# A change to a kernel

A Trainium2 kernel in raw Bass. Each change is traced through the code before it is run; then its result is given, and at the end why.

## The inputs

From the reference program:

~~~python
D_MODEL = 1024
BATCH = 1
SEQ = 256
DEPTH = 2
GRID_W = 64
CTX_LEN = 256
HEAD_DIM = 64
N_Q_HEADS = 12
N_KV_HEADS = 4
Q_PER_KV = N_Q_HEADS // N_KV_HEADS
ATTN_WIDTH = N_Q_HEADS * HEAD_DIM
KV_WIDTH = N_KV_HEADS * HEAD_DIM
N_FOURIER_GROUPS = 4
FOURIER_GROUP_DIM = 64
FOURIER_WIDTH = N_FOURIER_GROUPS * FOURIER_GROUP_DIM
MIX_WIDTH = ATTN_WIDTH + FOURIER_WIDTH
EVEN_IN_WIDTH = ATTN_WIDTH + 2 * KV_WIDTH + FOURIER_WIDTH
EVEN_SPLITS = (ATTN_WIDTH, ATTN_WIDTH + KV_WIDTH, ATTN_WIDTH + 2 * KV_WIDTH)
CONV_WIDTH = D_MODEL
CONV_K = 3
D_FF = 2816
N_EXPERTS = 8
TOP_K = 2
D_EXPERT = 3584
Q_BLOCK = 128
ROPE_THETA = 10000.0
ROPE_AXIS_DIM = HEAD_DIM // 2
NORM_EPS = 1e-6
N_EVEN = (DEPTH + 1) // 2
N_ODD = DEPTH // 2
kernel_name = 'hybrid_fourier_gqa_shortconv_moe_dit'
_drawn_inputs = setup_inputs
def setup_inputs(seed: int = 0) -> dict:
    key = jax.random.key(seed)
    ks = jax.random.split(key, 21)
    D = D_MODEL
    f32 = jnp.float32
    return {
        'x': jax.random.normal(ks[0], (BATCH, SEQ, D), f32),
        'c': jax.random.normal(ks[1], (BATCH, D), f32),
        'ctx': jax.random.normal(ks[2], (BATCH, CTX_LEN, D), f32),
        'c_ctx': jax.random.normal(ks[3], (D,), f32),
        'ada_w': _normal(ks[4], (DEPTH, D, 6 * D), D),
        'ada_b': 0.02 * jax.random.normal(ks[5], (DEPTH, 6 * D), f32),
        'norm_w': 1.0 + 0.05 * jax.random.normal(ks[6], (DEPTH, 4, D), f32),
        'e_w_in': _normal(ks[7], (N_EVEN, D, EVEN_IN_WIDTH), D),
        'e_q_gain': 1.0 + 0.05 * jax.random.normal(ks[8], (N_EVEN, HEAD_DIM), f32),
        'e_k_gain': 1.0 + 0.05 * jax.random.normal(ks[9], (N_EVEN, HEAD_DIM), f32),
        'e_w_out': _normal(ks[10], (N_EVEN, MIX_WIDTH, D), MIX_WIDTH),
        'e_ffn_gate': _normal(ks[11], (N_EVEN, D, D_FF), D),
        'e_ffn_up': _normal(ks[12], (N_EVEN, D, D_FF), D),
        'e_ffn_down': _normal(ks[13], (N_EVEN, D_FF, D), D_FF),
        'o_w_in': _normal(ks[14], (N_ODD, D, 3 * CONV_WIDTH), D),
        'o_conv_w': _normal(ks[15], (N_ODD, CONV_K, CONV_WIDTH), CONV_K),
        'o_w_out': _normal(ks[16], (N_ODD, CONV_WIDTH, D), CONV_WIDTH),
        'o_router': _normal(ks[17], (N_ODD, D, N_EXPERTS), D),
        'o_exp_gate': _normal(ks[18], (N_ODD, N_EXPERTS, D, D_EXPERT), D),
        'o_exp_up': _normal(ks[19], (N_ODD, N_EXPERTS, D, D_EXPERT), D),
        'o_exp_down': _normal(ks[20], (N_ODD, N_EXPERTS, D_EXPERT, D), D_EXPERT),
    }
def setup_inputs(seed=0):
    import zlib
    import numpy as np
    out = dict(_drawn_inputs(seed))
    spreads = {}
    factors = {'e_q_gain': 3.7, 'e_k_gain': 2.891}
    for name, (base, spread) in spreads.items():
        noise = np.random.default_rng([zlib.crc32(name.encode()), seed]).standard_normal(out[name].shape)
        drawn = base * np.exp(spread * noise) if base else spread * noise
        out[name] = jnp.asarray(drawn.astype(out[name].dtype))
    for name, factor in factors.items():
        out[name] = (out[name] * factor).astype(out[name].dtype)
    return out
~~~

## The kernel

This version passes the check below. Parts that the changes do not touch are left out, as marked.

~~~python
from contextlib import ExitStack
import numpy as np
import concourse.bass as bass
from concourse import mybir
P = 128
D = 1024
KD = D // P
SEQ = 256
TB = SEQ // P
CTX = 256
NKB = (SEQ + CTX) // P
HD = 64
# ... lines 13 to 17 left out
D_FF = 2816
NF = D_FF // P
E = 8
DE = 3584
NFE = DE // P
EPS = 1e-6
SCALE = HD ** -0.5
# ... lines 25 to 35 stand in the diff
ALU = mybir.AluOpType
ACT = mybir.ActivationFunctionType
AX = mybir.AxisListType.X
ADA1_FROM = 3
def stream_order():
    order = [("mod", j) for j in range(4)] + [("win", j) for j in range(3)]
    ada0 = [("ada0", s, h) for s in range(4) for h in range(2)]
# ... lines 43 to 52 left out
    return order
ORDER = stream_order()
AT = {what: n for n, what in enumerate(ORDER)}
BASE = len(ORDER)
GU_UNITS = NFE // 2
PER_EXPERT = GU_UNITS + NFE // 4
UNITS = BASE + E * PER_EXPERT
# ... lines 60 to 66 stand in the diff
        def sb(name, shape, dt=F32):
            return ctx.enter_context(nc.sbuf_tensor(name, shape, dt))
        def sem(name):
            return ctx.enter_context(nc.semaphore(name))
        ring = sb("ring", [P, RING, UNIT])
        x = sb("x", [P, TB, D])
        hT = sb("hT", [P, KD, SEQ])
        xn = sb("xn", [P, TB, D])
        aT = sb("aT", [P, NFE * SEQ])
        hTe = sb("hTe", [P, KD, SEQ])
        acc = sb("acc", [P, 6 * D])
        gg = sb("gg", [P, 2, D])
        vec = sb("vec", [P, V_END])
        cst = sb("cst", [P, C_END])
        silu_c = sb("silu_c", [P, KD, 2])
        ab = sb("ab", [P, 5, 2, KD])
        mods0 = sb("mods0", [P, 2, KD, 2])
# ... lines 84 to 93 stand in the diff
        mod_part = xn[:, :, :].rearrange("p b (h n) -> p (b h) n", h=2)
        qT = hTe[:, 0:PAIRS, :]
        mixT = hT
        q_tok = aT[:, 0:1536].rearrange("p (b n) -> p b n", b=TB)
        k_tok = aT[:, 1536:2560].rearrange("p (b n) -> p b n", b=NKB)
        probs = aT[:, 0:2048].rearrange("p (r n) -> p r n", r=4)
        probsT = aT[:, 3584:5632].rearrange("p (r n) -> p r n", r=4)
        v_tok = aT[:, 2560:3584].rearrange("p (b n) -> p b n", b=NKB)
        f_tok = aT[:, 3584:4096].rearrange("p (b n) -> p b n", b=TB)
        dftL = aT[:, 4096:5120].rearrange("p (b n) -> p b n", b=TB)
        dftD = aT[:, 5120:5376].rearrange("p (b n) -> p b n", b=2)
        roped = aT[:, 5376:5888]
        rope_t = aT[:, 5888:6400].rearrange("p (w c b n) -> p w c b n", w=2, c=2, b=TB)
        gain_t = aT[:, 6400:6656].rearrange("p (w c n) -> p w c n", w=2, c=2)
        rotated = aT[:, 6656:7168]
        fA = [roped, rotated]
        red_rows = rotated
        gated = hTe[:, 0:4, :]
        gated_e = hT[:, 0:4, :].rearrange("p (r k) t -> p r k t", r=2)
        aT_e = aT[:, :].rearrange("p (u b n) -> p u b n", b=2, n=256)
        conv_in = hTe[:, :, :].rearrange("p k t -> p (k t)")[:, 0:2 * (SEQ + 2)].rearrange("p (r n) -> p r n", r=2)
        conv_c = hTe[:, 4:6, :]
# ... lines 116 to 121 stand in the diff
        iota, before = acc[:, 5632:5888], acc[:, 5888:6016]
        def small(a, n, w):
            return acc[:, 6016 + a:6016 + a + 2 * n].rearrange("p (b e) -> p b e", b=TB)[:, :, 0:w]
        logit, tmp8, first, second, chosen = (small(16 * i, 8, 8) for i in range(5))
        slot_of, weight_of = small(80, 9, 9), small(98, 9, 9)
        landed = [sem(f"landed{s}") for s in range(RING)]
        used = [sem(f"used{s}") for s in range(RING)]
        small_in, x_in_s, ctx_in_s, tables_in = sem("small_in"), sem("x_in"), sem("ctx_in"), sem("tables_in")
        rows_in, bias_in, late_in = sem("rows_in"), sem("bias_in"), sem("late_in")
        acc_zero, tables_ok, psum_zero, eps_ok = sem("acc_zero"), sem("tables_ok"), sem("psum_zero"), sem("eps_ok")
        silu_ok, mod_sums, mod_ok = sem("silu_ok"), sem("mod_sums"), sem("mod_ok")
        dchain, achain, pchain = sem("dve_chain"), sem("act_chain"), sem("pool_chain")
        root, xn_ok, xT_ok, x_ok = sem("root"), sem("xn_ok"), sem("xT_ok"), sem("x_ok")
        hT_act, hT_dve, raw_act, raw_dve = sem("hT_act"), sem("hT_dve"), sem("raw_act"), sem("raw_dve")
        proj, square, ssum, qk_root = sem("proj"), sem("square"), sem("ssum"), sem("qk_root")
        head_ok, v_ok = sem("head_ok"), sem("v_ok")
        kT_ps, kT_ok, fA_ps, fA_ok, qT_ps, qT_ok, f_ps, f_ok = (
            sem(n) for n in ("kT_ps", "kT_ok", "fA_ps", "fA_ok", "qT_ps", "qT_ok", "f_ps", "f_ok"))
        score, negmax, prob, probT_ps, probT_ok, pv, o_ok = (
            sem(n) for n in ("score", "negmax", "prob", "probT_ps", "probT_ok", "pv", "o_ok"))
        y_ps, kz_zero, norm_p, mod_rows, mod_part_ok = (
            sem(n) for n in ("y_ps", "kz_zero", "norm_p", "mod_rows", "mod_part_ok"))
        red_ps, red_ok, rows_ok, ada_acc = sem("red_ps"), sem("red_ok"), sem("rows_ok"), sem("ada_acc")
        gu_ps, silu_out, a_ok = sem("gu_ps"), sem("silu_out"), sem("a_ok")
        c_out, z_ok, conv_ps = sem("c_out"), sem("z_ok"), sem("conv_ps")
        logit_ps, exp_in, exp_out, chosen_ok, rank_ps, width_ok = (
            sem(n) for n in ("logit_ps", "exp_in", "exp_out", "chosen_ok", "rank_ps", "width_ok"))
        sel_ok, selw_ok, gather_ps, hTe_act, hTe_dve = (
            sem(n) for n in ("sel_ok", "selw_ok", "gather_ps", "hTe_act", "hTe_dve"))
# ... lines 151 to 156 stand in the diff
        def wait_landed(eng, what):
            n = AT[what]
            eng.wait_ge(landed[n % RING], 16 * (n // RING + 1))
        def used_up(ins, what):
            ins.then_inc(used[AT[what] % RING], 1)
        def pre_stat(norm, b):
            c = 4 * (TB * norm + b)
# ... lines 164 to 168 left out
        hstat = sb("hstat", [P, 3, 40])
        att = sb("att", [P, 3, TB * NQ])
        rt = sb("rt", [P, 8, TB])
# ... lines 172 to 178 left out
        def _(sp):
            sp.dma_start(vec[:, :], vecs).then_inc(small_in, 16)
            sp.dma_start(cst[:, :], consts).then_inc(small_in, 16)
# ... lines 182 to 185 left out
            with sp.Fori(1, UNITS // RING) as lap:
                for s in range(RING):
                    sp.wait_ge(used[s], lap)
                    sp.dma_start(ring[:, s, :], stream[lap * RING + s, :, :]).then_inc(landed[s], 16)
            for s in range(UNITS % RING):
                sp.wait_ge(used[s], UNITS // RING)
                sp.dma_start(ring[:, s, :], stream[UNITS - UNITS % RING + s, :, :]).then_inc(landed[s], 16)
        @block.gpsimd
        def _(pool):
            pool.memset(acc[:, 0:4096], 0.0).then_inc(pchain, 1)
# ... lines 196 to 198 left out
            pool.dma_start(gain_t.rearrange("p w c n -> p (w c n)"), gains.to_broadcast([P, 256])).then_inc(tables_in, 16)
            pool.wait_ge(pchain, 1)
            pool.dma_start(acc[0:1, 0:4096], ada_b[0:1, 2048:6144]).then_inc(bias_in, 16)
            for i in range(2):
                pool.dma_start(gg[:, i, :], norm_w[2 * i + 1:2 * i + 2, :].to_broadcast([P, D])).then_inc(rows_in, 16)
            pool.wait_ge(proj, 4)
            pool.memset(kz, 0.0).then_inc(kz_zero, 1)
            pool.wait_ge(red_ps, 6)
            pool.wait_ge(score, TB * NQ)
            pool.wait_ge(f_ps, 1)
# ... lines 209 to 219 stand in the diff
            def link(ins):
                links[0] += 1
                ins.then_inc(achain, 1)
                act.wait_ge(achain, links[0])
            def rms(src, junk, st, n):
                link(act.activation(junk, src, ACT.Square, accum_out=st[0]))
                act.activation(st[1], st[0], ACT.Sqrt, bias=eps[:, 0:1], scale=1.0 / n).then_inc(root, 1)
# ... lines 227 to 231 left out
            for b in range(TB):
                rms(x[:, b, :], xn[:, b, :], pre_stat(0, b), D)
# ... lines 234 to 265 left out
            for j in range(2):
                for a in range(2):
                    rows = slice(a * HD, (a + 1) * HD)
                    act.activation(kz[rows, 2 * j + a, :], ps[rows, j, :], ACT.Copy).then_inc(kT_ok, 1)
# ... lines 270 to 302 left out
            for j in range(NF):
                act.wait_ge(gu_ps, j + 1)
                act.activation(gated[:, j % 4, :], ps[:, j % 4, 0:SEQ], ACT.Silu).then_inc(silu_out, 1)
            post_pre(1, 3)
            for j in range(KD):
# ... lines 308 to 310 left out
                act.activation(conv_c[:, j % 2, :], ps[:, 2 * (j % 2), SEQ:2 * SEQ], ACT.Copy).then_inc(c_out, 1)
# ... lines 312 to 314 left out
            def take_gather(count):
                for k in range(KD // 2):
                    if k % 2 == 0:
                        act.wait_ge(gather_ps, count + k // 2 + 1)
                    act.activation(hTe[:, k, :], ps[:, k // 2, (k % 2) * SEQ:(k % 2 + 1) * SEQ], ACT.Identity,
                                   bias=ab[:, 4, 1, k:k + 1], scale=ab[:, 4, 0, k:k + 1]).then_inc(hTe_act, 1)
# ... lines 321 to 323 left out
            which = act.alloc_register("act_which")
            act.reg_load(widths, widths_at[0:1, 0:1])
            with act.Fori(0, E) as e:
                act.reg_alu(which, widths, 7, ALU.bitwise_and)
                act.reg_alu(widths, widths, 3, ALU.logical_shift_right)
                def take_turned(u):
                    act.wait_ge(eT_ps, e * GU_UNITS + u + 1)
                    act.activation(aT_e[:, u, :, :].rearrange("p b n -> p (b n)"), ps[:, 6 + u % 2, :],
                                   ACT.Copy).then_inc(eT_ok, 1)
                def silu_units(wide):
                    for u in range(GU_UNITS):
                        act.wait_ge(e_ps, e * GU_UNITS + u + 1)
                        q = 2 * (u % 2)
                        act.activation(gated_e[:, u % 2, :, :], ps[:, q:q + 2, 0:SEQ], ACT.Silu).then_inc(e_silu, 1)
                        if u and not wide:
                            take_turned(u - 1)
                        if u == 5:
                            act.wait_ge(selT_ps, e + 1)
                            act.activation(selT[:, :, :].rearrange("p b t -> p (b t)"), ps[:, 4, :],
                                           ACT.Copy).then_inc(selT_ok, 1)
                    if wide:
                        act.sem_inc(eT_ok, GU_UNITS)
                    else:
                        take_turned(GU_UNITS - 1)
                with act.If_lt(which, WIDE):
# ... lines 349 to 359 stand in the diff
                rms(y_sum[:, b, :], xn[:, b, :], post_stat(3, b), D)
            for b in range(TB):
                act.wait_ge(x_ok, 3 * TB + b + 1)
                act.dma_start(out[b * P:(b + 1) * P, :], x[:, b, :]).then_inc(stored, 16)
            act.wait_ge(stored, 16 * TB)
        @block.vector
        def _(dve):
            links = [0]
            def link(ins):
                links[0] += 1
                ins.then_inc(dchain, 1)
                dve.wait_ge(dchain, links[0])
# ... lines 372 to 374 left out
            def norm_rows(src, dst, st):
# ... lines 376 to 378 left out
                dve.tensor_scalar(dst, src, st[2], None, ALU.mult).then_inc(xn_ok, 1)
# ... lines 380 to 402 left out
            for k in range(KD):
                dve.tensor_scalar(hT[:, k, :], hT[:, k, :], ab[:, 0, 0, k:k + 1], ab[:, 0, 1, k:k + 1],
                                  ALU.mult, ALU.add).then_inc(hT_dve, 1)
            def ada_unit(layer, s, h, parts=range(4), cols=slice(0, D)):
# ... lines 407 to 422 left out
                dve.wait_ge(used[n % RING], n // RING + 1)
                dve.sem_inc(ada_acc, 1)
            def head_block(blk):
# ... lines 426 to 433 left out
                dve.tensor_reduce(hcols(0, blk), heads, AX, ALU.add).then_inc(ssum, 1)
# ... lines 435 to 438 left out
                if 2 <= blk < NKB:
                    dve.tensor_tensor(heads, heads, gain_t[:, 1, 0:1, :].to_broadcast([P, nh, HD]),
                                      ALU.mult).then_inc(head_ok, 1)
# ... lines 442 to 451 left out
                dve.tensor_tensor(dst, roped[:, 0:nh * HD], rotated[:, 0:nh * HD], ALU.add).then_inc(head_ok, 1)
                dve.wait_ge(head_ok, blk + 1)
# ... lines 454 to 467 left out
            for n in range(TB * NQ + 6):
# ... lines 469 to 473 left out
                if 0 <= m < TB * NQ:
                    dve.wait_ge(prob, m + 1)
                    link(dve.reciprocal(att[:, 2, m:m + 1], att[:, 1, m:m + 1]))
                    dve.tensor_scalar(probs[:, m % 4, :], probs[:, m % 4, :], att[:, 2, m:m + 1], None,
                                      ALU.mult).then_inc(norm_p, 1)
                if n < TB * NQ:
                    unit, half, k = 3 + n // 8, (n // 4) % 2, n % 4
# ... lines 481 to 486 left out
            def gate_half(i, bank):
                half = gg[:, i // 2, (i % 2) * BANK:(i % 2 + 1) * BANK]
                dve.tensor_tensor(half, half, ps[:, bank, :], ALU.mult).then_inc(red_ok, 1)
            def rows_out(bank):
                dve.tensor_copy(red_rows, ps[:, bank, :]).then_inc(rows_ok, 1)
            def factors(pre, bank, g):
                def blocks(a):
# ... lines 494 to 496 left out
                dve.scalar_tensor_tensor(out=blocks(ab[:, pre, 0, :]), in0=src[:, 2:4, :], scalar=1.0,
                                         in1=blocks(vec[:, V_G + KD * g:V_G + KD * (g + 1)]), op0=ALU.add,
                                         op1=ALU.mult).then_inc(red_ok, 1)
# ... lines 500 to 509 left out
            def post_pre(post, pre):
                for b in range(TB):
# ... lines 512 to 517 left out
                    dve.tensor_tensor(x[:, b, :], x[:, b, :], xn[:, b, :], ALU.add).then_inc(x_ok, 1)
                    norm_rows(x[:, b, :], xn[:, b, :], pre_stat(pre, b))
                    dve.wait_ge(xT_ok, TB * pre + b + 1)
                    for k in range(KD // 2, KD):
                        dve.tensor_scalar(hT[:, k, b * P:(b + 1) * P], ps[:, 5 + 2 * b, (k % 4) * P:(k % 4 + 1) * P],
                                          ab[:, pre, 0, k:k + 1], ab[:, pre, 1, k:k + 1], ALU.mult,
                                          ALU.add).then_inc(hT_dve, 1)
            post_pre(0, 2)
            units1 = [(s, h) for s in range(6) for h in range(2)]
            for j in range(NF):
                dve.wait_ge(silu_out, j + 1)
                dve.tensor_tensor(aT[:, j * SEQ:(j + 1) * SEQ], gated[:, j % 4, :], ps[:, j % 4, SEQ:2 * SEQ],
                                  ALU.mult).then_inc(a_ok, 1)
# ... lines 531 to 542 left out
            for j in range(KD):
# ... lines 544 to 553 left out
                dve.tensor_tensor(aT[:, j * SEQ:(j + 1) * SEQ], conv_s[:, r, :], ps[:, 2 * r, 0:SEQ],
                                  ALU.mult).then_inc(z_ok, 1)
# ... lines 556 to 563 left out
            for i in range(4):
                dve.memset(y_sum[:, i // 2, (i % 2) * BANK:(i % 2 + 1) * BANK], 0.0).then_inc(comb_ok, 1)
# ... lines 566 to 569 left out
            def rb(i):
                return rt[:, i, :].unsqueeze(2).to_broadcast([P, TB, E])
            revb = rev.unsqueeze(1).to_broadcast([P, TB, E])
            dve.wait_ge(logit_ps, 1)
            link(dve.tensor_copy(logit, ps[:, 0, 0:TB * E].rearrange("p (b e) -> p b e", b=TB)))
            def top(values, mask, i):
                link(dve.tensor_reduce(rt[:, i, :], values, AX, ALU.max))
                link(dve.tensor_tensor(mask, values, rb(i), ALU.is_equal))
                link(dve.tensor_tensor(mask, mask, revb, ALU.mult))
                link(dve.tensor_reduce(rt[:, 2, :], mask, AX, ALU.max))
                link(dve.tensor_tensor(mask, revb, rb(2), ALU.is_equal))
            top(logit, first, 0)
            link(dve.scalar_tensor_tensor(out=tmp8, in0=first, scalar=-3.0e38, in1=logit, op0=ALU.mult, op1=ALU.add))
            top(tmp8, second, 1)
            dve.tensor_tensor(chosen, first, second, ALU.add).then_inc(chosen_ok, 1)
            dve.tensor_tensor(rt[:, 3, :], rt[:, 1, :], rt[:, 0, :], ALU.subtract).then_inc(exp_in, 1)
            dve.wait_ge(exp_out, 1)
# ... lines 587 to 597 stand in the diff
            link(dve.tensor_scalar(slot_of[:, :, 0:E], slot_of[:, :, 0:E], -1.0, None, ALU.add))
            count = ps[0:1, 2, 0:E]
            wsum = hstat[0:1, 0, 0:E]
            link(dve.tensor_scalar(wsum, count, float(WIDTHS[0]), None, ALU.is_gt))
            for w in WIDTHS[1:-1]:
                link(dve.scalar_tensor_tensor(out=wsum, in0=count, scalar=float(w), in1=wsum, op0=ALU.is_gt, op1=ALU.add))
            link(dve.tensor_tensor(wsum, wsum, pow8, ALU.mult))
            link(dve.tensor_reduce(hstat[0:1, 1, 0:1], wsum, AX, ALU.add))
            dve.tensor_copy(widths_at[:, :], hstat[0:1, 1, 0:1]).then_inc(width_ok, 1)
            def select(e, weighted):
                for b in range(TB):
                    at = slot_of[:, b, bass.ds(e, 1)]
                    if weighted:
                        last = dve.tensor_scalar(selw[:, b, :], iota, at, weight_of[:, b, bass.ds(e, 1)],
                                                 ALU.is_equal, ALU.mult)
                    else:
                        last = dve.tensor_scalar(sel[:, b, :], iota, at, None, ALU.is_equal)
                last.then_inc(selw_ok if weighted else sel_ok, 1)
            def take_gather(count):
                for k in range(KD // 2, KD):
                    if k % 2 == 0:
                        dve.wait_ge(gather_ps, count + k // 2 + 1)
                    dve.tensor_scalar(hTe[:, k, :], ps[:, k // 2, (k % 2) * SEQ:(k % 2 + 1) * SEQ],
                                      ab[:, 4, 0, k:k + 1], ab[:, 4, 1, k:k + 1], ALU.mult,
                                      ALU.add).then_inc(hTe_dve, 1)
# ... lines 623 to 631 stand in the diff
                    dve.tensor_tensor(aT_e[:, u, :, :], gated_e[:, u % 2, :, :], ps[:, q:q + 2, SEQ:2 * SEQ],
                                      ALU.mult).then_inc(e_a, 1)
# ... lines 634 to 644 stand in the diff
                    dve.tensor_tensor(part, part, ps[:, 4 + i, :], ALU.add).then_inc(comb_ok, 1)
            for b in range(TB):
                st = post_stat(3, b)
                roots[0] += 1
                dve.wait_ge(root, roots[0])
                link(dve.reciprocal(st[2], st[1]))
                link(dve.scalar_tensor_tensor(out=xn[:, b, :], in0=y_sum[:, b, :], scalar=st[2],
                                              in1=gg[:, 1, :], op0=ALU.mult, op1=ALU.mult))
                dve.tensor_tensor(x[:, b, :], x[:, b, :], xn[:, b, :], ALU.add).then_inc(x_ok, 1)
        @block.tensor
        def _(pe):
            def turn_rows(src, bank0, order):
                for b in range(TB):
                    pe.wait_ge(xn_ok, order * TB + b + 1)
# ... lines 659 to 707 left out
            pe.wait_ge(head_ok, 4)
# ... lines 709 to 722 left out
            pe.wait_ge(head_ok, 8)
# ... lines 724 to 770 left out
            for i in range(2):
                pe.matmul(ps[:, i, :], ones, acc[:, i * BANK:(i + 1) * BANK], start=True, stop=True).then_inc(red_ps, 1)
# ... lines 773 to 779 left out
            def columns(bank):
# ... lines 781 to 785 left out
            def turn(pre, b, before=None):
                pe.wait_ge(xn_ok, TB * pre + b + 1)
# ... lines 788 to 793 left out
            def wait_hT(pre, b, k):
                half = KD // 2
                pe.wait_ge(hT_act if k < half else hT_dve, KD + KD * (pre - 2) + half * b + k % half + 1)
# ... lines 797 to 843 left out
            for j in range(4):
                gu_products(j, P, SEQ, ("gu", 0) if j == 2 else None).then_inc(gu_ps, 1)
            for j in range(4, NF):
# ... lines 847 to 849 left out
                gu_products(j, 0, SEQ, None if j % 2 else ("gu", j // 2 - 1)).then_inc(gu_ps, 1)
                if j == 5:
                    pe.wait_ge(ada_acc, 8)
                    for i in range(2):
                        c = 3 * D + i * BANK
                        pe.matmul(ps[:, 4 + i, :], ones, acc[:, c:c + BANK], start=True, stop=True).then_inc(red_ps, 1)
# ... lines 856 to 865 left out
            def conv_products(i, t0, t1):
                j, part = i // 3, i % 3
                w = slot(("owin", i // 4)).rearrange("p (f k n) -> p f k n", f=4, k=KD)
                bank, c = (2 * (j % 2) + 1, 0) if part == 2 else (2 * (j % 2), part * SEQ)
# ... lines 870 to 899 left out
            def gates_conv():
                pe.wait_ge(z_ok, KD)
                for i in range(4):
                    c = (5 if i >= 2 else 2) * D + (i % 2) * BANK
                    pe.matmul(ps[:, i, :], ones, acc[:, c:c + BANK], start=True, stop=True).then_inc(red_ps, 1)
# ... lines 905 to 912 left out
            for b in range(TB):
                if b == 1:
                    turn(4, 1)
                for k in range(KD):
                    wait_hT(4, b, k)
                    last = pe.matmul(ps[:, 0, b * E:(b + 1) * E], hT[:, k, b * P:(b + 1) * P], router[:, k, :],
                                     start=(k == 0), stop=(k == KD - 1))
                    if (b, k) == (0, 0):
                        used_up(last, ("owout", 1))
            last.then_inc(logit_ps, 1)
            pe.wait_ge(chosen_ok, 1)
            pe.wait_ge(late_in, 16)
            pe.matmul(ps[:, 1, 0:E], before, chosen[:, 0, :], start=True, stop=True)
            pe.matmul(ps[:, 1, E:2 * E], ones, chosen[:, 0, :], start=True, stop=False)
# ... lines 927 to 948 stand in the diff
                pe.reg_alu(which, widths, 7, ALU.bitwise_and)
                pe.reg_alu(widths, widths, 3, ALU.logical_shift_right)
            def enter_arm(name):
                for i, width in enumerate(WIDTHS[:-1]):
                    pe.br_eq(which, i, on_true=f"arm{width}", on_false=f"{name}_not{width}")
                    nc.switch_bb(f"{name}_not{width}")
                pe.br(f"arm{WIDTHS[-1]}")
            def is_wide(width):
                return WIDTHS.index(width) >= WIDE
            def wide_steps(width):
                return [(b, g, k) for b in range(2) for g in range(2) for k in range(KD)] if is_wide(width) else []
            def done_before(width, u):
                if not is_wide(width) and any(n == 32 for _, n in BLOCKS[width]):
                    return [] if u % 2 else [u - 2, u - 1] if u else []
                return [u - 1] if u else []
            def turn(e, width, u):
                pe.wait_ge(e_a, e * GU_UNITS + u + 1)
                if u >= 2:
                    pe.wait_ge(eT_ok, e * GU_UNITS + u - 1)
# ... lines 968 to 974 left out
            def gate_up(e, width):
                for u in range(GU_UNITS):
                    landed_of(e, u)
                    if u >= 2:
                        pe.wait_ge(e_a, e * GU_UNITS + u - 1)
                    done, count = done_before(width, u), 0
                    for b, g, k in wide_steps(width):
# ... lines 982 to 984 left out
                        if count < len(done):
                            last.then_inc(used[(BASE + done[count]) % RING], 1)
                        count += 1
                    for b, (s0, n) in enumerate([] if is_wide(width) else BLOCKS[width]):
                        tiles = P // n
                        if tiles == 4 and u % 2 == 0:
                            continue
                        bank = 2 * (u % 2) + b
                        for k in range(KD):
                            for r in range(tiles):
# ... lines 995 to 1001 left out
                                if count < len(done):
                                    last.then_inc(used[(BASE + done[count]) % RING], 1)
                                count += 1
# ... lines 1005 to 1007 left out
                    if u and not is_wide(width):
                        turn(e, width, u - 1)
                    if u == 5:
                        pe.wait_ge(selw_ok, e + 1)
                        for b, (s0, n) in enumerate(BLOCKS[width]):
                            for t in range(TB):
                                for r in range(P // n):
                                    last = pe.matmul(ps[n * r:n * (r + 1), 4, b * SEQ + t * P:b * SEQ + (t + 1) * P],
                                                     selw[:, t, s0:s0 + n], ident, start=True, stop=True)
                        last.then_inc(selT_ps, 1)
# ... lines 1018 to 1059 stand in the diff
            next_width()
            enter_arm("first")
            for width in WIDTHS:
                with nc.body(f"arm{width}", parent=program, valid_engines=on_pe):
                    e = pe.snap(at, min_val=0, max_val=E - 1)
                    pe.wait_ge(hTe_act, e * 4 + 4)
                    pe.wait_ge(hTe_dve, e * 4 + 4)
# ... lines 1067 to 1081 stand in the diff
                    enter_arm(f"after{width}")
            nc.switch_bb("experts_done", parent=program)
def kernel(**inputs):
    import concourse.bacc as bacc
    from concourse.bass_utils import run_bass_kernel_spmd
    a = {k: np.ascontiguousarray(v) for k, v in inputs.items()}
    f32 = np.float32
    stream = np.empty((UNITS, P, UNIT), f32)
    ada_w = a["ada_w"].reshape(2, KD, P, 6, D)
    cols = [h * HD + i for h in HEAD_ORDER for i in range(HD)]
    w_in = a["e_w_in"][0]
    w_in = np.concatenate([w_in[:, AW:AW + 2 * KW], w_in[:, cols], w_in[:, AW + 2 * KW:]], axis=1)
    w_out = np.concatenate([a["e_w_out"][0][cols], a["e_w_out"][0][AW:]], axis=0)
    def rows(w, j):
# ... lines 1096 to 1100 left out
    for n, (kind, *j) in enumerate(ORDER):
        if kind == "mod":
            half = ada_w[0, :, :, j[0] // 2, (j[0] % 2) * BANK:(j[0] % 2 + 1) * BANK]
# ... lines 1104 to 1106 left out
        elif kind in ("ada0", "ada1"):
# ... lines 1108 to 1122 left out
    for e in range(E):
        for j in range(GU_UNITS):
            gu = gate_up(a["o_exp_gate"][0, e], a["o_exp_up"][0, e], j)
            stream[BASE + e * PER_EXPERT + j] = gu.transpose(2, 1, 0, 3, 4).reshape(P, UNIT)
        for j in range(NFE // 4):
            stream[BASE + e * PER_EXPERT + GU_UNITS + j] = rows(a["o_exp_down"][0, e], j)
    def by_channel(v):
        return np.moveaxis(v.reshape(*v.shape[:-1], KD, P), -1, 0)
    vecs = np.concatenate([
        by_channel(np.stack([a["c"][0], a["c_ctx"]])).transpose(0, 2, 1).reshape(P, -1),
        by_channel(a["ada_b"][0, :2 * D].reshape(2, D)).reshape(P, -1),
        by_channel(a["norm_w"][:, [0, 2]]).reshape(P, -1),
        by_channel(a["o_conv_w"][0]).reshape(P, -1),
        a["o_router"][0].reshape(KD, P, E).transpose(1, 0, 2).reshape(P, -1)], axis=1)
    assert vecs.shape[1] == V_END
# ... lines 1138 to 1144 stand in the diff
    ang = np.stack([(pos // GRID_W).astype(f32)[:, None] * freq, (pos % GRID_W).astype(f32)[:, None] * freq], axis=1)
    cos, sin = np.cos(ang.astype(np.float64)), np.sin(ang.astype(np.float64))
    rope = np.stack([np.stack([cos, cos], axis=2), np.stack([-sin, sin], axis=2)]).reshape(2, TB, P, HD)
    rope = rope.transpose(2, 0, 1, 3).reshape(P, -1)
    rope = np.stack([rope * SCALE, rope], axis=1).reshape(P, -1).astype(f32)
    t = 2 * np.pi * np.outer(pos, pos) / SEQ
    g = 2 * np.pi * np.outer(np.arange(FG), np.arange(FG)) / FG
    over_t = np.concatenate([np.cos(t), np.sin(t)], axis=1).reshape(TB, P, 2 * SEQ).transpose(1, 0, 2) / SEQ ** 0.5
    over_g = np.concatenate([np.kron(np.eye(2), np.cos(g)), -np.kron(np.eye(2), np.sin(g))], axis=1) / FG ** 0.5
    dft = np.concatenate([over_t.reshape(P, -1), over_g], axis=1).astype(f32)
    swap = np.arange(HD).reshape(2, 2, 16)[:, ::-1].reshape(-1)
    gains = np.concatenate([a["e_q_gain"][0], a["e_q_gain"][0][swap], a["e_k_gain"][0], a["e_k_gain"][0][swap]])[None]
# ... lines 1157 to 1168 left out
~~~

## The check

Each version is built for the chip and then run in the instruction-level simulator with its race detector on. The run must end, and the outputs must be finite and agree with the reference within bounds. A version can fail by a data race, a semaphore race, a deadlock, NaN or inf, wrong values, a read of memory that it has not written, or a refusal by the build. The simulator fills memory that was never written with NaN and refuses most reads of bytes that still belong to an earlier tile.

## Change 1, to the kernel above

~~~diff
--- before.py
+++ after.py
@@ -25,11 +25,19 @@
 RING = 7
 UNIT = 4096
 BANK = 512
+PART = 256
 WIDTHS = (64, 96, 128, 144, 160, 192, 256)
 WIDE = 2
+TURN_AFTER = 3
 BLOCKS = {64: [(0, 64)], 96: [(0, 64), (64, 32)], 128: [(0, 128)], 144: [(0, 128), (128, 32)],
           160: [(0, 128), (128, 32)],
           192: [(0, 128), (128, 64)], 256: [(0, 128), (128, 128)]}
+COMBINE = {
+    128: [(t, 0, h, 0, 512) for t in range(2) for h in range(2)],
+    64: [(t, r, r, 0, 512) for t in range(2) for r in range(2)],
+    32: [(t, r, r // 2, r % 2 * 256, 256) for t, r in
+         ((0, 0), (0, 2), (1, 1), (1, 3), (0, 1), (0, 3), (1, 0), (1, 2))],
+}
 HEAD_ORDER = [h for g in range(2) for i in range(3) for h in (6 * g + i, 6 * g + 3 + i)]
 F32 = mybir.dt.float32
 I32 = mybir.dt.int32
@@ -60,7 +68,7 @@
 assert PER_EXPERT % RING == 0 and len(WIDTHS) <= 8
 LAPS = PER_EXPERT // RING
 V_C, V_B0, V_G, V_CONV, V_ROUTER, V_END = 0, 16, 32, 64, 88, 152
-C_ID, C_ONE, C_REV, C_PICK, C_ROWS, C_POW, C_END = 0, 128, 256, 264, 266, 270, 278
+C_ID, C_ONE, C_REV, C_PICK, C_ROWS, C_POW, C_ROW0, C_END = 0, 128, 256, 264, 266, 270, 278, 286
 def build(nc, stream, x_in, ctx_in, vecs, consts, rope, dft, gains, ada_b, norm_w, late, out):
     ctx = ExitStack()
     with ctx:
@@ -84,10 +92,14 @@
         stat = sb("stat", [P, 128])
         eps = sb("eps", [P, 1])
         widths_at = sb("widths_at", [1, 1], I32)
+        row_of = sb("row_of", [P, TB * 2])
+        row_at = sb("row_at", [P, TB * 2], I32)
+        rows_of_experts = nc.dram_tensor("rows_of_experts", (E * SEQ, D), F32).ap()
         ps = ctx.enter_context(nc.psum_tensor("ps", [P, 8, BANK], F32))
         ident, ones, rev = cst[:, C_ID:C_ID + P], cst[:, C_ONE:C_ONE + P], cst[:, C_REV:C_REV + E]
         pick, pick_rows = cst[:, C_PICK:C_PICK + 2], cst[:, C_ROWS:C_ROWS + 4]
         pow8 = cst[0:1, C_POW:C_POW + E]
+        row0 = cst[:, C_ROW0:C_ROW0 + E]
         ctx_x = hTe[:, :, :].rearrange("p k t -> p (k t)").rearrange("p (b d) -> p b d", b=TB)
         hTc = acc[:, 4096:6144].rearrange("p (k t) -> p k t", k=KD)
         kz = acc[:, 4096:6144].rearrange("p (j t) -> p j t", j=NKV)
@@ -116,6 +128,7 @@
         conv_s = hTe[:, 6:8, :]
         y_sum = acc[:, 0:2048].rearrange("p (b d) -> p b d", b=TB)
         y_slot = acc[:, 2048:4096].rearrange("p (b d) -> p b d", b=2)
+        zeros = aT[:, 5632:6656]
         sel = acc[:, 4096:4608].rearrange("p (b s) -> p b s", b=TB)
         selw = acc[:, 4608:5120].rearrange("p (b s) -> p b s", b=TB)
         selT = acc[:, 5120:5632].rearrange("p (b t) -> p b t", b=2)
@@ -151,6 +164,8 @@
         e_ps, e_silu, e_a, eT_ps, eT_ok, selT_ps, selT_ok, ye_ps, ye_act, ye_dve, comb_ps, comb_ok = (
             sem(n) for n in ("e_ps", "e_silu", "e_a", "eT_ps", "eT_ok", "selT_ps", "selT_ok", "ye_ps", "ye_act", "ye_dve",
                              "comb_ps", "comb_ok"))
+        rows_zero, rows_at_ok, rows_out_s, rows_back = (
+            sem(n) for n in ("rows_zero", "rows_at_ok", "rows_out", "rows_back"))
         stored = sem("stored")
         def slot(what):
             return ring[:, AT[what] % RING, :]
@@ -209,11 +224,31 @@
             pool.memset(acc[:, :], 0.0).then_inc(pchain, 1)
             pool.wait_ge(pchain, 2)
             pool.dma_start(acc[0:1, :], ada_b[1:2, :]).then_inc(bias_in, 16)
+            pool.wait_ge(head_ok, 8)
+            pool.memset(zeros, 0.0).then_inc(pchain, 1)
+            pool.wait_ge(pchain, 3)
+            pool.dma_start(rows_of_experts.rearrange("(p r) d -> p r d", p=P),
+                           zeros.unsqueeze(1).to_broadcast([P, E * SEQ // P, D])).then_inc(rows_zero, 16)
             pool.wait_ge(x_ok, 2 * TB)
             for i in range(2):
                 pool.dma_start(gg[:, i, :], norm_w[4 + 2 * i + 1:4 + 2 * i + 2, :].to_broadcast([P, D])).then_inc(rows_in, 16)
             pool.wait_ge(red_ps, 13)
             pool.dma_start(acc[:, 5632:6016], late).then_inc(late_in, 16)
+            pool.wait_ge(rows_zero, 16)
+            pool.wait_ge(xn_ok, 5 * TB)
+            pool.wait_ge(rows_at_ok, 1)
+            for b in range(TB):
+                for j in range(2):
+                    pool.indirect_dma_start(
+                        out=rows_of_experts, in_=xn[:, b, :], in_offset=None,
+                        out_offset=bass.IndirectOffsetOnAxis(ap=row_at[:, 2 * b + j:2 * b + j + 1], axis=0),
+                    ).then_inc(rows_out_s, 16)
+            pool.wait_ge(rows_out_s, 16 * 2 * TB)
+            for e in range(E):
+                n = min(e + 1, E - 1)
+                pool.wait_ge(gather_ps, 4 * (e + 1))
+                pool.dma_start(xn[:, :, :], rows_of_experts[n * SEQ:(n + 1) * SEQ, :].rearrange(
+                    "(b p) d -> p b d", p=P)).then_inc(rows_back, 16)
         @block.scalar
         def _(act):
             links = [0]
@@ -349,11 +384,10 @@
                     silu_units(False)
                 with act.Else():
                     silu_units(True)
-                act.wait_ge(ye_ps, e + 1)
-                for b in range(2):
+                take_gather(e * 4 + 4)
+                for b in (1, 0):
+                    act.wait_ge(ye_ps, e * 4 + 4 - 2 * b)
                     act.activation(y_slot[:, b, 0:BANK], ps[:, 4 + 2 * b, :], ACT.Copy).then_inc(ye_act, 1)
-                with act.If(e < E - 1):
-                    take_gather(e * 4 + 4)
             act.activation(stat[:, 127:128], eps[:, 0:1], ACT.Sqrt)
             for b in range(TB):
                 act.wait_ge(comb_ok, 4 * E + 2 * b + 2)
@@ -587,11 +621,11 @@
             link(dve.tensor_scalar(rt[:, 5, :], rt[:, 4, :], 1.0, None, ALU.add))
             link(dve.reciprocal(rt[:, 6, :], rt[:, 5, :]))
             link(dve.tensor_tensor(rt[:, 7, :], rt[:, 4, :], rt[:, 6, :], ALU.mult))
-            link(dve.tensor_tensor(first, first, rb(6), ALU.mult))
-            link(dve.tensor_tensor(second, second, rb(7), ALU.mult))
+            link(dve.tensor_tensor(logit, first, rb(6), ALU.mult))
+            link(dve.tensor_tensor(tmp8, second, rb(7), ALU.mult))
             link(dve.memset(weight_of, 0.0))
             link(dve.memset(slot_of, -1.0))
-            link(dve.tensor_tensor(weight_of[:, :, 0:E], first, second, ALU.add))
+            link(dve.tensor_tensor(weight_of[:, :, 0:E], logit, tmp8, ALU.add))
             dve.wait_ge(rank_ps, 1)
             link(dve.scalar_tensor_tensor(out=slot_of[:, :, 0:E], in0=ps[:, 1, 0:TB * E].rearrange("p (b e) -> p b e", b=TB),
                                           scalar=1.0, in1=chosen, op0=ALU.add, op1=ALU.mult))
@@ -623,9 +657,14 @@
             select(0, False)
             select(0, True)
             take_gather(0)
+            link(dve.tensor_tensor(logit, slot_of[:, :, 0:E], row0.unsqueeze(1).to_broadcast([P, TB, E]), ALU.add))
+            link(dve.tensor_tensor(first, first, logit, ALU.mult))
+            link(dve.tensor_tensor(second, second, logit, ALU.mult))
+            at = row_of.rearrange("p (b j) -> p b j", j=2)
+            link(dve.tensor_reduce(at[:, :, 0], first, AX, ALU.add))
+            link(dve.tensor_reduce(at[:, :, 1], second, AX, ALU.add))
+            dve.tensor_copy(row_at[:, :], row_of[:, :]).then_inc(rows_at_ok, 1)
             with dve.Fori(0, E) as e:
-                dve.wait_ge(gather_ps, e * 4 + 4)
-                select(e + 1, False)
                 for u in range(GU_UNITS):
                     dve.wait_ge(e_silu, e * GU_UNITS + u + 1)
                     q = 2 * (u % 2)
@@ -634,11 +673,10 @@
                     if u == 7:
                         dve.wait_ge(selT_ps, e + 1)
                         select(e + 1, True)
-                dve.wait_ge(ye_ps, e + 1)
-                for b in range(2):
+                take_gather(e * 4 + 4)
+                for b in (1, 0):
+                    dve.wait_ge(ye_ps, e * 4 + 3 - 2 * b)
                     dve.tensor_copy(y_slot[:, b, BANK:2 * BANK], ps[:, 5 + 2 * b, :]).then_inc(ye_dve, 1)
-                with dve.If(e < E - 1):
-                    take_gather(e * 4 + 4)
                 for i in range(4):
                     dve.wait_ge(comb_ps, e * 4 + i + 1)
                     part = y_sum[:, i // 2, (i % 2) * BANK:(i % 2 + 1) * BANK]
@@ -927,22 +965,28 @@
             pe.matmul(ps[:, 1, E:2 * E], before, chosen[:, 1, :], start=False, stop=True)
             pe.matmul(ps[0:1, 2, 0:E], ones[:, 0:1], chosen[:, 0, :], start=True, stop=False)
             pe.matmul(ps[0:1, 2, 0:E], ones[:, 0:1], chosen[:, 1, :], start=False, stop=True).then_inc(rank_ps, 1)
-            def gather(e, columns, before=None):
+            def gather():
                 for j in range(4):
                     for i in range(2):
                         for b in range(TB):
-                            last = pe.matmul(ps[:, j, i * SEQ:i * SEQ + columns],
-                                             xn[:, b, (2 * j + i) * P:(2 * j + i + 1) * P],
-                                             sel[:, b, 0:columns], start=(b == 0), stop=(b == TB - 1))
-                            if (j, i, b) == (0, 0, 0) and before is not None:
-                                last.then_inc(used[before], 1)
+                            last = pe.matmul(ps[:, j, i * SEQ:(i + 1) * SEQ], xn[:, b, (2 * j + i) * P:(2 * j + i + 1) * P],
+                                             sel[:, b, :], start=(b == 0), stop=(b == TB - 1))
+                    last.then_inc(gather_ps, 1)
+            def turn_expert(e):
+                pe.wait_ge(rows_back, e * 16 + 16)
+                pe.wait_ge(e_a, e * GU_UNITS + GU_UNITS)
+                for j in range(4):
+                    for i in range(2):
+                        for b in range(TB):
+                            last = pe.transpose(ps[:, j, i * SEQ + b * P:i * SEQ + (b + 1) * P],
+                                                xn[:, b, (2 * j + i) * P:(2 * j + i + 1) * P], ident)
                     last.then_inc(gather_ps, 1)
             def landed_of(e, i):
                 n = BASE + i
                 pe.wait_ge(landed[n % RING], e * (16 * LAPS) + 16 * (n // RING + 1))
                 return n % RING
             pe.wait_ge(sel_ok, 1)
-            gather(0, SEQ)
+            gather()
             on_pe, program = {pe.engine}, nc.cur_bb.parent
             widths, which, at = (pe.alloc_register(f"pe_{n}") for n in ("widths", "which", "expert"))
             def next_width():
@@ -1018,42 +1062,61 @@
             def down(e, width):
                 pe.wait_ge(selT_ok, e + 1)
                 done, count = done_before(width, GU_UNITS), 0
+                blocks = list(enumerate(BLOCKS[width]))
+                final = NFE // 4 - 1
                 for d in range(NFE // 4):
                     s = landed_of(e, GU_UNITS + d)
                     pe.wait_ge(e_a if is_wide(width) else eT_ok, e * GU_UNITS + 2 * d + 2)
                     w = ring[:, s, :].rearrange("p (f n) -> p f n", f=4)
-                    for b, (s0, n) in enumerate(BLOCKS[width]):
+                    if d == final and len(blocks) * 2 - (blocks[-1][1][1] < P) < 4:
+                        pe.sem_inc(ye_ps, 4 - len(blocks) * 2 + (blocks[-1][1][1] < P))
+                    for b, (s0, n) in (blocks[::-1] if d == final else blocks):
                         tiles = P // n
+                        cols = min(D // tiles, BANK)
                         if d == 0 and b == 1 and not is_wide(width):
                             pe.wait_ge(eT_ok, (e + 1) * GU_UNITS)
-                        for h in range(2):
+                        for h in range(D // tiles // cols)[::-1 if d == final else 1]:
+                            bank = 2 * b + h
                             for f in range(4):
-                                j, r = 4 * d + f, f % tiles
+                                j = 4 * d + f
                                 u = j // 2 if tiles < 4 else 2 * d + 1
                                 c = n * (f % 2 if tiles < 4 else f)
                                 a_T = aT_e[:, u, b, c:c + n]
                                 if is_wide(width):
                                     a_T = aT_e[:, j // 2, j % 2, s0:s0 + n]
-                                last = pe.matmul(ps[n * r:n * (r + 1), 4 + 2 * b + h, :], a_T,
-                                                 w[:, f, h * BANK:(h + 1) * BANK],
-                                                 start=(j < tiles), stop=(j >= NFE - tiles))
-                                if count < len(done):
-                                    last.then_inc(used[(BASE + done[count]) % RING], 1)
-                                count += 1
-                        if d < NFE // 4 - 1 and b == len(BLOCKS[width]) - 1:
+                                for r in range(tiles):
+                                    c = (h + r) * cols
+                                    last = pe.matmul(ps[n * r:n * (r + 1), 4 + bank, 0:cols], a_T, w[:, f, c:c + cols],
+                                                     start=(j == 0), stop=(j == NFE - 1))
+                                    if count < len(done):
+                                        last.then_inc(used[(BASE + done[count]) % RING], 1)
+                                    count += 1
+                            if d == final:
+                                last.then_inc(ye_ps, 2 if (b, width) == (1, 96) else 1)
+                        if d < final and b == len(blocks) - 1:
                             last.then_inc(used[s], 1)
                         if d == 0 and b == 0 and not is_wide(width):
                             turn(e, width, GU_UNITS - 1)
-                last.then_inc(ye_ps, 1)
+                    if d == TURN_AFTER:
+                        turn_expert(e)
                 if is_wide(width):
                     pe.sem_inc(eT_ps, GU_UNITS)
-            def combine(blocks):
-                for i in range(4):
-                    for b in range(blocks):
-                        last = pe.matmul(ps[:, 4 + i, :], selT[:, b, (i // 2) * P:(i // 2 + 1) * P],
-                                         y_slot[:, b, (i % 2) * BANK:(i % 2 + 1) * BANK],
-                                         start=(b == 0), stop=(b == blocks - 1))
-                    last.then_inc(comb_ps, 1)
+            def combine(e, width):
+                pe.wait_ge(ye_act, e * 2 + 2)
+                pe.wait_ge(ye_dve, e * 2 + 2)
+                blocks = BLOCKS[width]
+                for b, (s0, n) in enumerate(blocks):
+                    pieces = COMBINE[n]
+                    for i, (t, r, half, c, cols) in enumerate(pieces):
+                        rows = slice(n * r, n * (r + 1))
+                        y0 = half * BANK if n == P else 0
+                        last = pe.matmul(ps[:, 4 + 2 * t + half, c:c + cols], selT[rows, b, t * P:(t + 1) * P],
+                                         y_slot[rows, b, y0:y0 + cols],
+                                         start=(b == 0), stop=(b == len(blocks) - 1 and i >= len(pieces) - 4))
+                        if b == 0 and i == 0:
+                            last.then_inc(used[(BASE + PER_EXPERT - 1) % RING], 1)
+                        elif b == len(blocks) - 1 and i > len(pieces) - 4:
+                            last.then_inc(comb_ps, 2 if i == len(pieces) - 3 else 1)
             pe.wait_ge(width_ok, 1)
             pe.reg_load(widths, widths_at[0:1, 0:1])
             pe.reg_mov(at, 0)
@@ -1067,15 +1130,7 @@
                     gate_up(e, width)
                     next_width()
                     down(e, width)
-                    with pe.If(e < E - 1):
-                        pe.wait_ge(sel_ok, e + 2)
-                        with pe.If_lt(which, WIDTHS.index(P) + 1):
-                            gather(e + 1, P, (BASE + PER_EXPERT - 1) % RING)
-                        with pe.Else():
-                            gather(e + 1, SEQ, (BASE + PER_EXPERT - 1) % RING)
-                    pe.wait_ge(ye_act, e * 2 + 2)
-                    pe.wait_ge(ye_dve, e * 2 + 2)
-                    combine(len(BLOCKS[width]))
+                    combine(e, width)
                     pe.reg_alu(at, at, 1, ALU.add)
                     pe.br_lt(at, E, on_true=f"after{width}", on_false="experts_done")
                     nc.switch_bb(f"after{width}")
@@ -1138,7 +1193,7 @@
     consts = np.concatenate([np.eye(P), np.ones((P, P)), np.tile(E - np.arange(E), (P, 1)),
                              np.arange(P)[:, None] % 32 == np.arange(2),
                              np.arange(P)[:, None] == 32 * np.arange(4),
-                             np.tile(8.0 ** np.arange(E), (P, 1))], axis=1).astype(f32)
+                             np.tile(8.0 ** np.arange(E), (P, 1)), np.tile(SEQ * np.arange(E), (P, 1))], axis=1).astype(f32)
     late = np.concatenate([np.tile(np.arange(SEQ), (P, 1)), np.triu(np.ones((P, P)), 1)], axis=1).astype(f32)
     pos = np.arange(SEQ)
     freq = (10000.0 ** (-np.arange(16, dtype=f32) / f32(16))).astype(f32)
~~~

### Trace

1. Hunks in order.
- Constants: `PART`, `TURN_AFTER`, `COMBINE`, `C_ROW0` (8 more columns of cst).
- New `row_of`, `row_at`, DRAM `rows_of_experts`, `zeros` = aT columns 5632:6656, four semaphores.
- Pool: memset of `zeros`, a zeroing DMA, four indirect scatters of xn, eight loads back into xn.
- ACT and DVE: `take_gather(e*4+4)` precedes the y_slot copies, with new ye_ps counts.
- DVE: weights go to logit and tmp8, the masks survive, and `row_at` is computed; `select(e+1, False)` is gone.
- PE: `turn_expert` replaces the later gathers; `down` splits output columns over the column tiles; `combine` is rewritten; the old sel_ok wait is gone.
- Host: eight `SEQ * np.arange(E)` columns.

2. Row indices. logit = slot + 256e. `first` and `second` are one-hot masks because the weight products no longer overwrite them. The sums give rows 0 to 2047, exact in fp32, and each chosen pair has its own row. `link` orders every step, and the copy to I32 raises rows_at_ok. The final logits are not needed after `top`, so overwriting logit is harmless. C_ROW0 is 278:286, and the host concatenation gives 278+8 columns. This closes.

3. Is DRAM read unwritten? The zeroing DMA covers 128×16 = 2048 rows. Pool waits rows_zero 16 before the scatters and rows_out_s 64 before the first load. Unused slots read zero. No NaN.

4. xn reuse. The load for e=0 waits gather_ps 4, so the first gather has read xn; the scatters have finished too. e=1 waits 8, which is turn_expert(0); e=7 waits 32, which is turn_expert(6). PE waits rows_back 16, 32, ..., 128, so the last redundant load lands before the final rms writes xn. xn_ok 10 covers pre-norm 4, the count that `turn(4, 1)` also needs.

5. Banks 0 to 3. `turn_expert` waits e_a `e*14+14`, so DVE has read every gate/up product and ACT came before it through e_silu. The old hTe has no remaining reader. At e=0 gather_ps rises 4 to 8 and `take_gather(4)` waits 5 to 8. The next arm waits for hTe_act and hTe_dve, so banks 0 to 3 are not rewritten before their readers end. At e=7 the extra turn only writes unused data.

6. ye_ps, by width, against DVE waits 1 (bank 7) and 3 (bank 5), ACT waits 2 (bank 6) and 4 (bank 4).
- 64: sem_inc 3, then bank 4 gives 4.
- 96: sem_inc 1, bank 6 by 2 gives 3, bank 4 gives 4.
- 128: sem_inc 2, then banks 5 and 4.
- 144, 160, 192: sem_inc 1, bank 6 gives 2, bank 5 gives 3, bank 4 gives 4.
- 256: banks 7, 6, 5, 4.
Every used bank is complete at its wait. Can an early sem_inc meet PE still writing bank 6 or 7 by a turn? At d=6 PE first waits eT_ok `e*14+14` in the narrow arms, so the turned units are read. Stale copies land in y_slot columns that `combine` does not use.

7. Layout of `down`. n=64: cols 512, row group r holds columns 512r. n=32: cols 256, group r holds 256r. n=128: h selects the half. All r share a_T, and start at j=0 clears only their own quadrants, as the Trainium skill's PSUM page says of zero regions. In `combine`, n=32 sends r to bank half r//2 at column 256(r%2), which matches. selT is replicated over `range(P // n)`.

8. Row tiles in `combine`. The PSUM page warns that different row tiles may not write one bank at once. For n=32 the pieces run banks 4,5,6,7,4,5,6,7 with r = 0,2,1,3,1,3,0,2. The second bank-4 piece uses row group 1, busy with the third piece, which began after the first bank-4 piece. The order spaces them. The counts: i = len-3 gives 2, then 1 and 1, so 4 per expert; the bank-4 stop precedes the double increment.

9. Ring. The last down slot is now released by the first matmul of `combine`, after the reads by `down`. One increment per expert remains; the extra one at e=7 has no waiter.

10. `zeros` before the memset. Columns 5632:5888 are the upper half of `roped`, which is also fA[0]; the rest is rope_t and gain_t. Pool has passed f_ps 1, score 24 and head_ok 8. DVE's table reads precede head_ok 8. The line that ties f_ps 1 to fA[0] is left out; nothing printed contradicts that it covers fA[0].

11. `zeros` after the DMA starts. The dense FFN writes aT columns up to 22×256 = 5632, and red_rows starts at 6656, so both miss it. Expert unit 11 writes 5632:6144 and unit 12 writes 6144:6656. What orders those writes behind the DMA's reads? rows_zero is waited on only by Pool, and PE learns of it through rows_back in `turn_expert`, after gate_up. That direct path is too late for expert 0.

12. Another path: the `late` load is issued later on the same Pool queue, and PE waits `late_in, 16` before ranking, which precedes every expert. The Trainium skill's DMA page says that all 16 engines post their +1 on SWDGE, and that each increment lands only after every earlier write of that engine. A full late_in therefore implies that the zero writes, and so their reads, are over. The same page warns against relying on queue placement between data descriptors, so this closing is indirect; a detector counting only a DMA's own semaphore would report a race here.

13. Deadlock. Pool needs rows_at_ok, which needs gather 0, which needs sel_ok 1; none needs Pool's loads. At d=3 PE's `turn_expert` waits for Pool and e_a only. ACT and DVE reach `take_gather` with no further need of PE's later work. No cycle.

14. Operands. Scatter and loads are DRAM to SBUF or the reverse on Pool; transposes are fp32 into PSUM; a matmul increment of 2 is new, and no printed line refuses it.

15. The arithmetic and the counts agree. The riskiest access is the zeroing DMA's read of `zeros` against unit 11 of expert 0, closed by `pe.wait_ge(late_in, 16)` through the strong order of the increments. A pass is the likelier forecast, with a data race the main alternative.

Verdict before the run: it passes the check (chance of passing: 57 in 100).

### Result

The version failed with a data race.

~~~text
PsumBankConflict: PSUM bank conflict (core 0): PE WRITE(ps) and the earlier PE WRITE(ps) both use PSUM bank 4, partitions 0-31, and nothing orders them: the earlier instruction is PE instruction #2301 and engine PE is only synchronized with PE instructions through #2296. PSUM collision: two Tensor Engine matmuls from different row tiles (stationary operands at SBUF partitions 0 and 32, tiling mode 32x128) write the same PSUM bank quadrant (partitions 0-127 and 0-127) without ordering. The PE array runs different row tiles of one tiling mode concurrently; on trn2 this is NRT error 1004 (PSUM_COLLISION) at 4 or more fp32 columns per matmul and silently wrong sums at 1-2 columns.
Prior Instruction I-4688 :  PE Matmult out=[dt.float32@ps_set+2048:[[4096, 128], [1, 256]]] in=[dt.float32@acc_set+3072:[[6144, 32], [1, 256]], dt.float32@acc_set+5376:[[6144, 32], [1, 128]]] start_tensor_calc=False stop_tensor_calc=False tile_size=(32, 128) tile_position=(0, 0) 
Current Instruction I-4692 :  PE Matmult out=[dt.float32@ps_set+2304:[[4096, 128], [1, 256]]] in=[dt.float32@acc_set+199680:[[6144, 32], [1, 256]], dt.float32@acc_set+201984:[[6144, 32], [1, 128]]] start_tensor_calc=False stop_tensor_calc=True tile_size=(32, 128) tile_position=(32, 0) 
~~~

## Trying a fix

PE instruction #2301 (I-4688) and I-4692 both write bank 4 from row tiles 0 and 32 in 32x128 mode, while PE is synchronized only through #2296. Offset 2048 is bank 4, column 0; 2304 is column 256. These are block 1's COMBINE[32] pieces `(0, 0)` and `(0, 1)`, i = 0 and i = 4. Three matmuls stand between them; step 8 took this spacing for an order, but no wait makes one. The COMBINE[32] order set it off. Banks 5, 6 and 7 repeat the slip at i = 5, 6, 7. COMBINE[64] and COMBINE[128] give each bank one row tile. PE must see the first four pieces complete before the fifth. A new semaphore does this; `comb_ps` cannot, because DVE counts it as finished banks. Arms without a 32-row block must add the same count.

~~~diff
--- before.py
+++ after.py
@@ -167,5 +167,5 @@
         rows_zero, rows_at_ok, rows_out_s, rows_back = (
             sem(n) for n in ("rows_zero", "rows_at_ok", "rows_out", "rows_back"))
-        stored = sem("stored")
+        stored, tiles_done = sem("stored"), sem("tiles_done")
         def slot(what):
             return ring[:, AT[what] % RING, :]
@@ -1106,7 +1106,11 @@
                 pe.wait_ge(ye_dve, e * 2 + 2)
                 blocks = BLOCKS[width]
+                if blocks[-1][1] != 32:
+                    pe.sem_inc(tiles_done, 4)
                 for b, (s0, n) in enumerate(blocks):
                     pieces = COMBINE[n]
                     for i, (t, r, half, c, cols) in enumerate(pieces):
+                        if n == 32 and i == 4:
+                            pe.wait_ge(tiles_done, e * 4 + 4)
                         rows = slice(n * r, n * (r + 1))
                         y0 = half * BANK if n == P else 0
@@ -1114,4 +1118,6 @@
                                          y_slot[rows, b, y0:y0 + cols],
                                          start=(b == 0), stop=(b == len(blocks) - 1 and i >= len(pieces) - 4))
+                        if n == 32 and i < 4:
+                            last.then_inc(tiles_done, 1)
                         if b == 0 and i == 0:
                             last.then_inc(used[(BASE + PER_EXPERT - 1) % RING], 1)
~~~

Pieces 0 to 3 write four different banks and raise `tiles_done` by four; piece 4 waits for `e * 4 + 4`, so each bank's second row tile starts after its first has finished. Other arms add four by `sem_inc`, which keeps the count equal for every expert. No matmul gets two increments, since 32-row blocks have b = 1 and `comb_ps` starts at i = 5. The remaining risks are a semaphore rule and a hidden fault in later experts or other arms. Chance of passing: 80 in 100.

The patched version passed the check.

The pass confirms that this conflict is gone and that `tiles_done` brings no race or deadlock in the simulated run; the patched version was not run on a chip. The patch cures the fault: the second four matmuls of a 32-row block start only after the first four have completed. It gives up their overlap, also across different banks, and keeps the rest of the change. The first paragraph of the try blames the order in `COMBINE[32]`, but no order of the pieces would do: the table puts two row tiles into every bank, and nothing but a wait or an explicit drain orders them. No other printed place needs it: within a block, `COMBINE[64]` and `COMBINE[128]` have one row tile per bank, and where a second block has other row tiles than the first it is in another tiling mode, while the message's rule is for row tiles of one mode. The printed text does not show which arms the run took; for an arm that it did not take, this rests on reading the code.

## Why change 1 failed

The deciding rule is in the Trainium skill's PSUM page: different row tiles may not write one bank at the same time, and software must order them. Different columns do not help, because the output partitions, and so all four quadrants, are shared.

Before the change, `combine` took `selT[:, b, ...]` and `y_slot[:, b, ...]` over all 128 partitions, so it had no second row tile to order.

An overlap on a chip gives error 1004 at this width; whether these two matmuls, four issues apart, do overlap there was not run.

The trace in hindsight. Step 8 went wrong. It found the rule, the bank order and the row groups, then closed with "The order spaces them."

That took piece 2 as a barrier: piece 4 needs row group 1, and piece 2 "began after the first bank-4 piece". Beginning after it does not show that piece 0's writes are over. The message says that the array runs different row tiles of one tiling mode concurrently; in-order starts and ends do not make piece 4 start after piece 0 ends.

Step 15 then ranked the `zeros` read as the riskiest access. The patched version keeps those lines and passed the check. The `ye_ps` totals of step 6 hold.

To carry over. When a change contracts over row groups of fewer than 128 partitions, list for each PSUM bank the row tiles that write it. Two different ones of one tiling mode that write a common quadrant of the bank, with no wait or explicit drain that holds the later write until the earlier one has completed, are a conflict, however the issue order is interleaved and whichever columns they take.
